# A change to a kernel

A Trainium2 kernel in raw Bass. Each change is traced through the code before it is run; then its result is given, and at the end why.

## The inputs

From the reference program:

~~~python
D_MODEL = 1024
BATCH = 1
SEQ = 1024
DEPTH = 1
DEC_BATCH = 8
DEC_SEQ = 1
PAST_LEN = 1024
PAGE_SIZE = 128
DIL_GROUPS = ((128, 1), (512, 4), (2048, 16))
N_GROUPS = len(DIL_GROUPS)
HEADS_PER_GROUP = 4
ATT_HEADS = N_GROUPS * HEADS_PER_GROUP
ATT_HEAD_DIM = 64
ATT_WIDTH = ATT_HEADS * ATT_HEAD_DIM
ATT_OUT_WIDTH = HEADS_PER_GROUP * ATT_HEAD_DIM
ALIBI_EXP = 8.0
DN_HEADS = 4
DN_HEAD_DIM = 128
DN_WIDTH = DN_HEADS * DN_HEAD_DIM
DN_CONV = 4
DN_CHUNK = 64
DT_MIN = 1e-3
DT_MAX = 1e-1
D_FF = 2816
FFN_CONV = 3
DEEPNORM_ALPHA = (2 * DEPTH) ** 0.25
DEEPNORM_BETA = (8 * DEPTH) ** -0.25
LN_EPS = 1e-5
RMS_EPS = 1e-6
OFF_DN_QKV = 3 * ATT_WIDTH
OFF_DN_Z = OFF_DN_QKV + 3 * DN_WIDTH
OFF_DN_BETA = OFF_DN_Z + DN_WIDTH
OFF_DN_A = OFF_DN_BETA + DN_HEADS
OFF_GATE = OFF_DN_A + DN_HEADS
IN_WIDTH = OFF_GATE + 2 * D_MODEL
kernel_name = 'hybrid_dilated_attn_gated_deltanet_convffn_deepnorm_step'
~~~

The reference program's inputs, by name, type and shape:

~~~text
x_prompt: float32 [1, 1024, 1024]
x_sample: float32 [8, 1, 1024]
cache_kv_w128: float32 [1, 8, 128, 2, 4, 64]
cache_kv_w512: float32 [1, 8, 512, 2, 4, 64]
cache_kv_w2048: float32 [1, 8, 1024, 2, 4, 64]
state_dn_conv: float32 [1, 8, 3, 1536]
state_dn_S: float32 [1, 8, 4, 128, 128]
state_ffn_conv: float32 [1, 8, 2, 2816]
w_in: float32 [1, 1024, 6408]
w_dn_conv: float32 [1, 4, 1536]
dn_a_log: float32 [1, 4]
dn_dt_bias: float32 [1, 4]
dn_onorm_w: float32 [1, 128]
w_att_out: float32 [1, 256, 1024]
w_dn_out: float32 [1, 512, 1024]
w_o: float32 [1, 1024, 1024]
ln1_g: float32 [1, 1024]
ln1_b: float32 [1, 1024]
w_up: float32 [1, 1024, 5632]
w_ffn_conv: float32 [1, 3, 2816]
b_ffn_conv: float32 [1, 2816]
w_down: float32 [1, 2816, 1024]
ln2_g: float32 [1, 1024]
ln2_b: float32 [1, 1024]
~~~

## The kernel

This version passes the check below. Parts that the changes do not touch are left out, as marked.

~~~python
import numpy as np
import concourse.bass as bass
from concourse import mybir
from collections import namedtuple
from contextlib import ExitStack
F32 = mybir.dt.float32
F32R = mybir.dt.float32r
ALU = mybir.AluOpType
ACT = mybir.ActivationFunctionType
AX = mybir.AxisListType
P = 128
D_MODEL, SEQ, SAMPLES = 1024, 1024, 8
# ... lines 13 to 17 left out
TOK = SEQ + SAMPLES
THIRDS = 3
TW = TOK // THIRDS
KT = D_MODEL // P
# ... lines 22 to 37 left out
TILES = SEQ // P
# ... lines 39 to 55 left out
PAIRS = KT // 2
# ... lines 57 to 72 left out
Later = namedtuple("Later", "sem spent")
def third(j):
    return slice(j * TW, (j + 1) * TW)
def build(nc, I, O):
    ctx = ExitStack()
    with ctx:
        def sem(name):
            return ctx.enter_context(nc.semaphore(name))
        def held(stack, name, shape, dt=F32):
            return stack.enter_context(nc.sbuf_tensor(name, shape, dt))
# ... lines 83 to 125 left out
        with middle:
# ... lines 127 to 157 left out
            part = ExitStack()
            with part:
                abuf = held(part, "abuf", [P, 3, 4, 66])
                amx = held(part, "amx", [P, 8, 4])
                ao = held(part, "ao", [P, 4, 64])
                of = held(part, "of", [P, 4, P])
                ATm = held(part, "ATm", [P, 2, 4 * P])
                us, XT, S = (held(part, n, [P, 4 * P]) for n in ("us", "XT", "S"))
                Xw, Loff, Yw = (held(part, n, [P, 4, HB]) for n in ("Xw", "Loff", "Yw"))
                LTq, XTq, Lo32, X, Y = (held(part, n, [P, 4, QB]) for n in ("LTq", "XTq", "Lo32", "X", "Y"))
                Lb = [held(part, f"Lb{n}", [P, 4, QB]) for n in range(2)]
                gT = held(part, "gT", [DN_H * TILES, P])
                qkt = held(part, "qkt", [P, 8, P])
                four = lambda ap: ap.rearrange("p (h k) -> p h k", h=4)
                XTf = four(XT[:])
            part = ExitStack()
            with part:
                sS = held(part, "sS", [P, DN_H, SAMPLES, P])
                sin = held(part, "sin", [P, 16, SAMPLES])
                s64 = held(part, "s64", [P, 6, 64])
                sdv = held(part, "sdv", [P, 2, 4, P])
                sdiag = held(part, "sdiag", [SAMPLES, 2, SAMPLES, DN_H])
                sof = held(part, "sof", [P, DN_H, SAMPLES])
        late = ExitStack()
        with late:
# ... lines 183 to 191 left out
            acc = held(late, "acc", [P, KT, TOK])
# ... lines 193 to 199 left out
            inv = held(late, "inv", [P, P])
            mt = ab[:, 0:TW]
            total, power = cc, gl
        with ExitStack() as part:
# ... lines 204 to 209 stand in the diff
        B7 = ctx.enter_context(nc.psum_tensor("B7", [P, 512], F32))
        consts_in, wba_in, wba_split = sem("consts_in"), sem("wba_in"), sem("wba_split")
        piece_in = [sem(f"piece_in{i}") for i in range(4)]
        x_in, state_in = piece_in, piece_in
# ... lines 214 to 238 left out
        ln_sq, ln_sum, ln_stat, ln_var, ln_root, ln_mean, ln_wide, ln_cent, ln_aff, h_high, h_low, ln_step = (
            sem(n) for n in ("ln_sq", "ln_sum", "ln_stat", "ln_var", "ln_root", "ln_mean", "ln_wide", "ln_cent", "ln_aff",
                             "h_high", "h_low", "ln_step"))
        fstate_in, f_zero, a_taken, f_step, f_gelu, f_prod = (
            sem(n) for n in ("fstate_in", "f_zero", "a_taken", "f_step", "f_gelu", "f_prod"))
        y_stored, ftail_stored = sem("y_stored"), sem("ftail_stored")
# ... lines 245 to 251 stand in the diff
        g_turned, g_stored, g_in = sem("g_turned"), sem("g_stored"), sem("g_in")
        decay_sum, decay_exp, decay_weighted = sem("decay_sum"), sem("decay_exp"), sem("decay_weighted")
        front_done = sem("front_done")
        squared, k_summed, k_rooted = sem("squared"), sem("k_summed"), sem("k_rooted")
# ... lines 256 to 263 left out
            sem("o_ready"), sem("s_ready"))
        o_squared, o_summed, o_rooted, on_ready, on_done, of_ready, of_high, of_low = (
            sem("o_squared"), sem("o_summed"), sem("o_rooted"), sem("on_ready"), sem("on_done"), sem("of_ready"),
            sem("of_high"), sem("of_low"))
        ae_ready, ae_exp, ao_ready, ao_done, ao_high, ao_low = (
# ... lines 269 to 274 stand in the diff
        q_low, first_low, hid_low_pool = Later(k_rooted, TILES), Later(o_rooted, TILES), Later(rs_ready, 2)
        s_sum, s_low_dve, w_sum, evicted, q_step = (
            Later(s, TILES) for s in (decay_weighted, at_ready, r_ready, o_summed, on_ready))
        quad_in, hid_out, res_saved = (Later(s, 16 * TILES) for s in (kq_in, v_in, dn_in))
        res_back = [Later(s, 16 * TILES) for s in (z_in, att_in, g_in)]
        hid_in = [Later(s, n) for s, n in ((dcst_in, 16), (ds_in, 16), (values_in, 80), (samp_in, 112), (kv_stored, 48), (squared, 2 * TILES))]
        def since(eng, s, n):
            eng.wait_ge(s.sem, n + s.spent)
# ... lines 283 to 303 left out
            def link(self, ins):
                self.n += 1
                ins.then_inc(self.s, 1)
                self.eng.wait_ge(self.s, self.base + self.n)
# ... lines 308 to 379 left out
        def mix_weights(f):
            if f < 2:
                return by_k(wh[:, f, :]), by_k(wl[:, f, :])
            c = (f // 2 - 1) * TW + f % 2 * P
            return hh[:, :, c:c + P], hl[:, :, c:c + P]
        def by_k(w):
            return w.rearrange("p (k c) -> p k c", c=P)
        def last_slices():
# ... lines 388 to 397 stand in the diff
                SUMMED[n] = s
        def two(q):
            return slice(2 * q, 2 * q + 2)
        LN_BANKS = ((B34[:, 0, :], B34[:, 1, :]), (B56[:, 0, :], B56[:, 1, :]), (B34[:, 0, :], B34[:, 1, :]))
        OPEN_A, OPEN_B = (U[:, 0, 0:TW], U[:, 2, 0:TW], U[:, 0, 0:TW]), (U[:, 1, 0:TW], B7[:, 0:TW], U[:, 2, 0:TW])
# ... lines 403 to 444 left out
        def _(sp):
# ... lines 446 to 531 left out
            def decays(t):
                sp.dma_start(ET[:].rearrange("p h q -> p (h q)"), g_scr[t:t + 1, :].to_broadcast([P, DN_H * P])).then_inc(
# ... lines 534 to 599 left out
            def x_of(f, n):
                sp.dma_start(acc[:, bass.ds(f, n), :], I["xT"][:, bass.ds(f, n), :]).then_inc(acc_in, 16)
# ... lines 602 to 627 left out
            def res_in(n, a, b):
                sp.dma_start(acc[:, a:b, :], res_scr[:, a:b, :]).then_inc(res_back[n].sem, 16)
            load(U_FFN + 2, 0)
            load(U_FFN + 3, 1)
            sp.wait_ge(ln_aff, THIRDS * PAIRS)
            sp.dma_start(res_scr, acc[:]).then_inc(res_saved.sem, 16)
# ... lines 634 to 677 left out
            for j in range(THIRDS):
                for q in range(PAIRS):
                    sp.wait_ge(ln_aff, (THIRDS + j) * PAIRS + q + 1)
                    sp.dma_start(O["y"][:, two(q), third(j)], acc[:, two(q), third(j)]).then_inc(y_stored, 16)
            sp.wait_ge(y_stored, 16 * THIRDS * PAIRS)
# ... lines 683 to 685 left out
        def _(pool):
            def low(u, par):
                pool.wait_ge(w_hi, u + 1)
                nc.gpsimd.tensor_tensor(wl[:, par, :], stage[:, par, :], wh[:, par, :].bitcast(F32),
                                        ALU.subtract).then_inc(w_lo, 1)
            def norm_root(t):
                pool.wait_ge(k_summed, t + 1)
# ... lines 693 to 700 left out
            nc.gpsimd.memset(phalf[:], 0.5).then_inc(half_set, 1)
            for u, par, _ in pairs(pool, 0, U_GATE):
                low(u, par)
            pool.wait_ge(half_set, 1)
# ... lines 705 to 721 left out
            def root(ln, j):
                pool.wait_ge(ln_var, ln * THIRDS + j + 1)
                nc.gpsimd.tensor_tensor(lst[0:SPOT, j, 8:12], lst[0:SPOT, j, 4:8], mhalf[0:SPOT, 0:SPOTS], ALU.pow).then_inc(
                    ln_root, 1)
            def h_lows(j, q):
                pool.wait_ge(h_high, j * PAIRS + q + 1)
                nc.gpsimd.tensor_tensor(hl[:, two(q), third(j)], acc[:, two(q), third(j)], hh[:, two(q), third(j)].bitcast(F32),
                                        ALU.subtract).then_inc(h_low, 1)
# ... lines 730 to 732 left out
            for f in range(2, KT):
                a, b = mix_weights(f)
                pool.wait_ge(w_hi, U_MIX + f + 1)
                nc.gpsimd.tensor_tensor(b, by_k(stage[:, f % 2, :]), a.bitcast(F32), ALU.subtract).then_inc(w_lo, 1)
            root(0, 0)
            root(0, 1)
            low(U_FFN, 0)
            low(U_FFN + 1, 1)
            for q in range(PAIRS):
# ... lines 742 to 744 left out
            root(0, 2)
# ... lines 746 to 749 left out
            def quad_low(w, p):
                since(pool, q_high, w * PRODUCTS + (p + 1))
                h, l = place(p)
                nc.gpsimd.tensor_tensor(l, SOURCE[p][0], fp(h), ALU.subtract).then_inc(q_low.sem, 1)
            def hidden_low(n, xs, k):
                since(pool, hid_high, n + 1)
                h, l, full = (t[:, k, :] for t in xs)
                nc.gpsimd.tensor_tensor(l, full, fp(h), ALU.subtract).then_inc(hid_low_pool.sem, 1)
# ... lines 758 to 767 left out
                if f < PIECES[-1]:
                    hidden_low(2 * KT + f, (xh, xl, xf), f)
                low(U_DOWN + KT + 2 + f, f % 2)
            for u in range(U_LAST + 1, U_QUAD):
                n = u - U_LAST - 1
# ... lines 773 to 780 stand in the diff
                hi, lo = x or (xh, xl)
                for n, (k, xk) in enumerate(ks):
                    w = slice(k * P, (k + 1) * P)
                    for m, (a, b) in enumerate(((wh, hi), (wl, hi), (wh, lo))):
                        ins = nc.tensor.matmul(dst, a[:, par, w], b[:, xk, third(j)],
# ... lines 786 to 788 left out
            def slice_start(u, par, j, n=KT):
                after(pe, taken, u * 3 + (j - 2))
                pe.wait_ge(w_lo, u + 1)
                return products(U[:, j, 0:TW], par, j, [(k, k) for k in range(n)], last=n == KT)
            def slice_rest(par, j, n):
                products(U[:, j, 0:TW], par, j, [(k, k) for k in range(n, KT)], first=False).then_inc(slice_done, 1)
            def unit_slice(u, par, j):
                slice_start(u, par, j).then_inc(slice_done, 1)
            ba_bank = (B34[0:16, 0, 0:TW], B34[0:16, 1, 0:TW], B56[0:16, 0, 0:TW])
            for k in range(KT):
# ... lines 799 to 801 left out
                for j in range(THIRDS):
                    nc.tensor.matmul(U[:, j, 0:TW], wh[:, 0, w], xh[:, k, third(j)], start=first, stop=False)
                if first:
                    pe.wait_ge(wba_split, 2)
                for j in range(THIRDS):
                    nc.tensor.matmul(ba_bank[j], wbr[:, k, :], xh[:, k, third(j)], start=first, stop=False)
                pe.wait_ge(w_lo, 1)
                for j in range(THIRDS):
                    nc.tensor.matmul(U[:, j, 0:TW], wl[:, 0, w], xh[:, k, third(j)], start=False, stop=False)
                pe.wait_ge(x_lo, k + 1)
                for j in range(THIRDS):
                    ins = nc.tensor.matmul(ba_bank[j], wbr[:, k, :], xl[:, k, third(j)], start=False, stop=last)
                if last:
                    ins.then_inc(ba_rows, 1)
                for j in range(THIRDS):
                    ins = nc.tensor.matmul(U[:, j, 0:TW], wh[:, 0, w], xl[:, k, third(j)], start=False, stop=last)
# ... lines 818 to 1070 left out
            nc.tensor.matmul(B34[:, 1, 64:128], s64[0:64, 1, 0:1].to_broadcast([64, P]), ident[0:64, 0:64], start=True,
# ... lines 1072 to 1082 left out
            for n in range(8):
# ... lines 1084 to 1088 left out
                for i in range(4):
                    col = h * SAMPLES + b0 + i
                    ins = nc.tensor.matmul(bank[:, i * P:(i + 1) * P], s64[:, 4, col:col + 1].to_broadcast([P, P]),
# ... lines 1092 to 1102 left out
            nc.tensor.matmul(B34[:, 1, 64:96], s64[0:32, 1, 1:2].to_broadcast([32, P]), ident[0:32, 0:32], start=True,
# ... lines 1104 to 1108 left out
            def branch(f, par, skip_wait):
                u = f + U_BRANCH
                pe.wait_ge(w_lo, u + 1)
                for j in range(THIRDS):
                    if not skip_wait:
                        pe.wait_ge(used, f * 3 + (j - 2))
                    products(U[:, j, 0:TW], par, j, [(k, k) for k in range(2)], (oh, ol))
                    products(dbank[j][:, 0:TW], par, j, [(k, k) for k in range(2, 6)], (oh, ol)).then_inc(slice_done, 1)
            for f in range(2):
                branch(f, f, f == 0)
            for f, par, _ in pairs(pe, 2, KT - 2):
                branch(f, par, False)
# ... lines 1121 to 1128 stand in the diff
                                               start=True, stop=True)
                ins.then_inc(ln_stat, 1)
                if j == 2:
                    pe.wait_ge(ln_cent, LN_CENTRED[ln])
                nc.tensor.matmul(spread[j][0][:, 0:TW], inv[:], total[:, third(j)], start=True, stop=True).then_inc(ln_mean, 1)
            def ln_spread(ln, j):
                pe.wait_ge(ln_root, ln * THIRDS + j + 1)
                for w in range(SPOTS):
                    ins = nc.tensor.matmul(spread[j][1][:, w * SPOT:(w + 1) * SPOT],
                                           lst[0:SPOT, j, 8 + w:9 + w].to_broadcast([SPOT, P]), ident[0:SPOT, 0:SPOT],
                                           start=True, stop=True)
                ins.then_inc(ln_wide, 1)
            def from_used(u, par, j, n, parts, ks):
                pe.wait_ge(used, n)
                pe.wait_ge(w_lo, u + 1)
                products(U[:, j, 0:TW], par, j, ks, parts).then_inc(slice_done, 1)
            all_k = [(k, k) for k in range(KT)]
            def mix_products(f, j, s, ks, first=True, last=True):
                a, b = mix_weights(f)
                for k in ks:
                    for m, (w, x) in enumerate(((a, xh), (b, xh), (a, xl))):
                        ins = nc.tensor.matmul(U[:, s % 3, 0:TW], w[:, k, :], x[:, k, third(j)],
# ... lines 1151 to 1176 left out
            def first_tile():
                pe.wait_ge(w_lo, U_FFN + 1)
                for j in range(THIRDS):
# ... lines 1180 to 1183 left out
                    for q in range(PAIRS):
                        pe.wait_ge(h_low, j * PAIRS + q + 1)
                        ffn_slice(OPEN_A[j], 0, j, slice(2 * q, 2 * q + 2), q == 0, q == PAIRS - 1)
# ... lines 1187 to 1197 left out
            def plain_tile(u):
                pe.wait_ge(a_taken, THIRDS)
                pe.wait_ge(w_lo, u + 1)
                for j in range(THIRDS):
                    if j:
                        pe.wait_ge(f_prod, THIRDS + 2 * j - 1)
                    products(U[:, j, 0:TW], 0, j, all_k, (hh, hl)).then_inc(slice_done, 1)
                for j in range(THIRDS):
                    pe.wait_ge(a_taken, THIRDS + j + 1)
                    pe.wait_ge(w_lo, u + 2)
                    products(U[:, j, 0:TW], 1, j, all_k, (hh, hl)).then_inc(slice_done, 1)
# ... lines 1209 to 1286 left out
        def _(act):
# ... lines 1288 to 1290 left out
            act.dma_start(bac[:], I["bac"].to_broadcast([P, 2, DN_H])).then_inc(consts_in, 16)
            def high(u, par):
                act.wait_ge(w_in[par], (u - par) * 8 + 16)
                after(act, slice_done, u * 3 - 3)
                nc.scalar.activation(wh[:, par, :], stage[:, par, :], ACT.Copy).then_inc(w_hi, 1)
            def take(u, j, dst):
                act.wait_ge(slice_done, u * 3 + (j + 1))
                nc.scalar.activation(dst, U[:, j, 0:TW], ACT.Copy).then_inc(taken, 1)
            high(0, 0)
            for i, (a, b) in enumerate(X_PIECES):
                act.wait_ge(x_in[i], 16)
                for k in range(a, b):
                    nc.scalar.activation(xh[:, k, :], xraw[:, k, :], ACT.Copy).then_inc(x_hi, 1)
                if i == 0:
                    act.wait_ge(wba_in, 16)
                    nc.scalar.activation(wbr[:, :, 0:8], wba[:], ACT.Copy).then_inc(wba_split, 1)
# ... lines 1307 to 1320 left out
            for b, par, g, n, prev, kind in blocks_of(act):
# ... lines 1322 to 1336 left out
                nc.scalar.activation(vtok[:, par, :], B7[:, 0:256], ACT.Copy).then_inc(v_taken, 1)
# ... lines 1338 to 1353 left out
                nc.scalar.activation(dst, src, ACT.Copy).then_inc(pt_taken, 1)
# ... lines 1355 to 1370 left out
            def quarter(u, par, j, c):
                if c == 5:
# ... lines 1373 to 1375 left out
                    nc.scalar.activation(gth[:, par, third(j)], U[:, j, 0:TW], ACT.Tanh, scale=0.5).then_inc(taken, 1)
# ... lines 1377 to 1383 left out
            nc.scalar.activation(flat[:, 2048:2304], B7[0:SAMPLES, 0:256], ACT.Copy).then_inc(samp_act, 1)
            act.wait_ge(samp_act, 1)
            nc.scalar.activation(sq[:, :, 0, :], sq[:, :, 0, :], ACT.Copy, scale=HD ** -0.5).then_inc(samp_act, 1)
# ... lines 1387 to 1389 left out
            nc.scalar.activation(qb[:, 2, :], B34[:, 1, 0:256], ACT.Copy).then_inc(samp_act, 1)
            beside.run(S_FILLS[1])
            act.wait_ge(cf_pe, 1)
            nc.scalar.activation(gT[:], B56[0:DN_H * TILES, 0, 0:P], ACT.Copy).then_inc(g_turned, 1)
# ... lines 1394 to 1397 left out
            nc.scalar.activation(onh[:], cst[:, C_ON:C_ON + 1], ACT.Copy, scale=0.5).then_inc(cf_act, 1)
# ... lines 1399 to 1404 left out
            def decay_of(t):
# ... lines 1406 to 1409 left out
                ins.then_inc(decay_exp, 1)
            def squares(t):
# ... lines 1412 to 1420 left out
            nc.scalar.activation(oh[:, 0:2, SEQ:TOK], osp, ACT.Copy).then_inc(ao_high, 1)
# ... lines 1422 to 1431 left out
            def update_of(t):
                act.wait_ge(u_done, t + 1)
                nc.scalar.activation(us[:], B34[:, 0, :], ACT.Copy, scale=-1.0).then_inc(u_taken, 1)
# ... lines 1435 to 1447 left out
            def out_squares(t):
                act.wait_ge(o_ready, t + 1)
                nc.scalar.activation(sqq[:], of[:], ACT.Square).then_inc(o_squared, 1)
            def out_high(t):
                act.wait_ge(of_ready, t + 1)
                nc.scalar.activation(oh[:, 2:6, t * P:(t + 1) * P], of[:], ACT.Copy).then_inc(of_high, 1)
# ... lines 1454 to 1458 left out
            for i, u, units in tiles():
# ... lines 1460 to 1477 left out
                for lv in range(LEVELS):
                    act.wait_ge(y_done, i * LEVELS + (lv + 1))
                    if lv < LEVELS - 1:
                        nc.scalar.activation(Y[:], four(B56[:, 1, 0:4 * QB]), ACT.Copy).then_inc(y_taken, 1)
                    else:
                        nc.scalar.activation(Yw[HI], four(B56[HI, 1, 0:4 * HB]), ACT.Copy).then_inc(y_taken, 1)
# ... lines 1484 to 1515 left out
                nc.scalar.activation(oh[:, 0:2, i * P:(i + 1) * P], B34[:, 0, 0:256].rearrange(
                    "p (n k) -> p n k", n=2), ACT.Copy).then_inc(ao_high, 1)
                if i + 1 < TILES:
                    squares(i + 1)
# ... lines 1520 to 1533 left out
            nc.scalar.activation(oh[:, 2:6, SEQ:TOK], sof[:], ACT.Copy).then_inc(of_high, 1)
            def merge_high(f):
                for j in range(THIRDS):
                    act.wait_ge(merged, f * 3 + (j + 1))
                    nc.scalar.activation(xh[:, bass.ds(f, 1), third(j)].squeeze(1), cc[:, third(j)], ACT.Copy,
                                         scale=0.5).then_inc(m_high, 1)
            for f, par, _ in pairs(act, 0, KT):
                high(f + (U_BRANCH + 1), 1 - par)
                merge_high(f)
            def square(f, j, s, count):
                act.wait_ge(used, count)
# ... lines 1545 to 1551 stand in the diff
                                               bias=cst[:, b + f:b + f + 1], scale=cst[:, g + f:g + f + 1])
                ins.then_inc(ln_aff, 1)
                if ln == 0:
                    act.wait_ge(ln_aff, j * PAIRS + q + 1)
                    act.wait_ge(slice_done, MIX_SLICE + 2 * KT + 4 + 2 * j)
                    nc.scalar.activation(hh[:, two(q), third(j)], acc[:, two(q), third(j)], ACT.Copy).then_inc(h_high, 1)
            def mix_high(f):
                act.wait_ge(w_in[f % 2], (U_MIX + f - f % 2) * 8 + 16)
                nc.scalar.activation(mix_weights(f)[0], by_k(stage[:, f % 2, :]), ACT.Copy).then_inc(w_hi, 1)
            def ffn_high(n):
                act.wait_ge(w_in[n], U_FFN * 8 + 16)
                act.wait_ge(slice_done, MIX_SLICE + 2 * KT + n + 1)
                nc.scalar.activation(wh[:, n, :], stage[:, n, :], ACT.Copy).then_inc(w_hi, 1)
# ... lines 1565 to 1576 left out
            def open_copy(j):
                act.wait_ge(slice_done, U_FFN * 3 + 2 * j + 1)
                nc.scalar.activation(ab[:, 2 + j * TW:2 + (j + 1) * TW], OPEN_A[j], ACT.Copy).then_inc(a_taken, 1)
            open_copy(0)
            for q in range(PAIRS - 1):
                affine(0, 2, q)
            open_copy(1)
            affine(0, 2, PAIRS - 1)
# ... lines 1585 to 1587 left out
            def plain_copy(j):
                act.wait_ge(slice_done, (U_FFN + 2) * 3 + (j + 1))
                nc.scalar.activation(ab[:, 2 + j * TW:2 + (j + 1) * TW], U[:, j, 0:TW], ACT.Copy).then_inc(a_taken, 1)
            def s_highs(n, i):
                since(act, s_sum, n)
                nc.scalar.activation(s_of(xh, i), s_of(xf, i), ACT.Copy).then_inc(s_high.sem, 1)
            def quad_high(w, p):
# ... lines 1595 to 1598 left out
                if isinstance(w, int) and w == 0:
                    if SLOT[p] < 4:
                        act.wait_ge(slice_done, (U_FFN + 3 + SLOT[p] // 2) * 3)
                    else:
                        since(act, res_saved, 16)
                        act.wait_ge(h_low, THIRDS * PAIRS)
                else:
                    since(act, p_done, w * PRODUCTS + (p + 1 - PRODUCTS))
                nc.scalar.activation(place(p)[0], SOURCE[p][0], ACT.Copy).then_inc(q_high.sem, 1)
            def hidden_high(xs, k):
                nc.scalar.activation(xs[0][:, k, :], xs[2][:, k, :], ACT.Copy).then_inc(hid_high.sem, 1)
            def p1_copy(w):
                since(act, p_done, w * PRODUCTS + 1)
                since(act, evicted, w * EVICTS - 5)
                nc.scalar.activation(p1[:], BANK_X, ACT.Copy).then_inc(p1_taken.sem, 1)
# ... lines 1614 to 1645 left out
            for x in range(2):
                act.wait_ge(w_in[x], (U_DOWN * 8) + 16)
                since(act, p_done, FINAL * PRODUCTS + 2 + 3 * x)
                nc.scalar.activation(wh[:, x, :], stage[:, x, :], ACT.Copy).then_inc(w_hi, 1)
# ... lines 1650 to 1667 left out
            for u in range(U_LAST + 1, U_QUAD):
                n = u - U_LAST - 1
                if n < 2:
                    act.wait_ge(w_in[u % 2], (u - u % 2) * 8 + 16)
                elif n % 2 == 0:
                    act.wait_ge(last_in[n // 2 - 1], 16)
# ... lines 1674 to 1685 stand in the diff
        def _(dve):
            nc.vector.memset(pre[:, 0, 0:3], 0.0).then_inc(zeroed, 1)
            nc.vector.memset(pre[:, 1, 0:3], 0.0).then_inc(conv_out, 1)
            nc.vector.memset(babuf[:], 0.0).then_inc(zeroed, 1)
            dve.wait_ge(wba_in, 16)
            dve.wait_ge(wba_split, 1)
            nc.vector.tensor_tensor(wbr[:, :, 8:16], wba[:], wbr[:, :, 0:8].bitcast(F32), ALU.subtract).then_inc(
                wba_split, 1)
            for k in range(KT):
                dve.wait_ge(x_hi, k + 1)
                nc.vector.tensor_tensor(xl[:, k, :], xraw[:, k, :], xh[:, k, :].bitcast(F32),
                                        ALU.subtract).then_inc(x_lo, 1)
            dve.wait_ge(ba_rows, 1)
            for j in range(THIRDS):
                src = (B34[0:16, 0, 0:TW], B34[0:16, 1, 0:TW], B56[0:16, 0, 0:TW])[j]
                ins = nc.vector.tensor_copy(cb[0:16, third(j)], src)
# ... lines 1702 to 1712 left out
            st.link(nc.vector.tensor_tensor(babuf[:, 1], babuf[:, 1], bac[:, 1, :].unsqueeze(1).to_broadcast(
# ... lines 1714 to 1723 left out
            st.link(nc.vector.scalar_tensor_tensor(babuf[:, 1], babuf[:, 1], -1.0, bac[:, 0, :].unsqueeze(1)
                                                   .to_broadcast([P, 9, DN_H]), ALU.mult, ALU.mult))
# ... lines 1726 to 1730 left out
            def sample_conv():
                tap = lambda i: cst[:, C_DNW:C_FFW].rearrange("p (f i) -> p f i", i=4)[:, :, i].unsqueeze(2).to_broadcast(
# ... lines 1733 to 1809 left out
            for n, (t, m) in enumerate(CACHED):
# ... lines 1811 to 1814 left out
                if n == 0:
                    dve.wait_ge(cf_act, 1)
                    st.link(nc.vector.tensor_copy(cf[:, 0, 0:32], B7[:, 0:32]))
                    nc.vector.tensor_tensor(cf[:, 3, 0:32], B7[:, 32:64], cf[:, 0, 0:32], ALU.subtract).then_inc(cf_dve, 1)
# ... lines 1819 to 1859 left out
            nc.vector.tensor_tensor(ol[:, 0:2, SEQ:TOK], B34[:, 1, 0:2 * SAMPLES].rearrange("p (n b) -> p n b", n=2),
                                    oh[:, 0:2, SEQ:TOK].bitcast(F32), ALU.subtract).then_inc(ao_low, 1)
# ... lines 1862 to 1877 left out
            def key_norms(t):
                dve.wait_ge(squared, t * 2 + 1)
                dn.link(nc.vector.tensor_reduce(small(0), sqk[:], AX.X, ALU.add))
                nc.vector.tensor_scalar(small(1), small(0), RMS_EPS, None, ALU.add).then_inc(k_summed, 1)
                dve.wait_ge(k_summed, t + 1)
# ... lines 1883 to 1889 left out
            def masks(t):
                eg, ekd = coefs(t)[1], coefs(t)[3]
                dve.wait_ge(decay_exp, t + 1)
# ... lines 1893 to 1913 left out
            def residual(t):
# ... lines 1915 to 1918 left out
                nc.vector.tensor_tensor(heads4(us[:]), heads4(us[:]), vp[:, t % 2], ALU.subtract).then_inc(r_ready, 1)
# ... lines 1920 to 1927 left out
            def out_norms(t):
                dve.wait_ge(o_squared, t + 1)
# ... lines 1930 to 1939 left out
            def out_low(t):
                dve.wait_ge(of_high, t + 1)
                nc.vector.tensor_tensor(ol[:, 2:6, t * P:(t + 1) * P], of[:], oh[:, 2:6, t * P:(t + 1) * P].bitcast(F32),
                                        ALU.subtract).then_inc(of_low, 1)
            key_norms(0)
            for i, _, _ in tiles():
# ... lines 1946 to 1960 left out
                for lv in range(LEVELS):
# ... lines 1962 to 1985 left out
                    if lv == 0:
# ... lines 1987 to 1991 left out
                        nc.vector.tensor_tensor(amx[:, 1:4, :], abuf[:, :, :, 65], amx[:, 0, :].unsqueeze(1)
                                                .to_broadcast([P, 3, 4]), ALU.subtract).then_inc(ae_ready, 1)
# ... lines 1994 to 2017 left out
                nc.vector.tensor_tensor(ol[:, 0:2, i * P:(i + 1) * P], B34[:, 0, 0:256].rearrange(
                    "p (n k) -> p n k", n=2), oh[:, 0:2, i * P:(i + 1) * P].bitcast(F32), ALU.subtract).then_inc(ao_low, 1)
# ... lines 2020 to 2070 left out
            nc.vector.tensor_tensor(ol[:, 2:6, SEQ:TOK], sof[:], oh[:, 2:6, SEQ:TOK].bitcast(F32),
                                    ALU.subtract).then_inc(of_low, 1)
# ... lines 2073 to 2075 left out
            for f, par, i in pairs(dve, 0, KT):
                dve.wait_ge(gates_in[par], (f - par) * 8 + 16)
                after(dve, m_low, f * 3)
                for j in range(THIRDS):
                    dve.wait_ge(slice_done, (f + U_BRANCH) * 3 + (j + 1))
                    nc.vector.scalar_tensor_tensor(cc[:, third(j)], gates[:, par, 0, third(j)], 1.0,
                                                   U[:, j, 0:TW], ALU.add, ALU.mult)
                    dve.wait_ge(merged, f * 3 + j)
                    nc.vector.scalar_tensor_tensor(mt, gates[:, par, 1, third(j)], 1.0,
                                                   dbank[j][:, 0:TW], ALU.add, ALU.mult).then_inc(used, 1)
                    dve.wait_ge(used, f * 3 + (j + 1))
                    nc.vector.tensor_tensor(cc[:, third(j)], cc[:, third(j)], mt, ALU.add).then_inc(merged, 1)
                for j in range(THIRDS):
                    dve.wait_ge(m_high, f * 3 + (j + 1))
                    x = (slice(None), bass.ds(f, 1), third(j))
                    nc.vector.scalar_tensor_tensor(xl[x].squeeze(1), cc[:, third(j)], 0.5, xh[x].squeeze(1).bitcast(F32),
                                                   ALU.mult, ALU.subtract).then_inc(m_low, 1)
            ls = Steps(dve, ln_step)
            spread = LN_BANKS
            def ln_sums(f, j, s, count, squares):
                if f == 0:
# ... lines 2097 to 2103 stand in the diff
                    ins.then_inc(ln_sum, 1)
                else:
                    ls.link(ins)
            def ln_moments(ln, j):
                dve.wait_ge(ln_stat, ln * THIRDS + j + 1)
                mean, var, scratch = lst[0:SPOT, j, 0:4], lst[0:SPOT, j, 4:8], lst[0:SPOT, j, 8:12]
                ls.link(nc.vector.tensor_copy(lst[0:SPOT, j, 0:8], B7[0:SPOT, 8 * j:8 * j + 8]))
                ls.link(nc.vector.tensor_tensor(scratch, mean, mean, ALU.mult))
                nc.vector.scalar_tensor_tensor(var, var, LN_EPS, scratch, ALU.add, ALU.subtract).then_inc(ln_var, 1)
            def spread_of(ln, j, n):
                return spread[j][n][:, 0:TW].unsqueeze(1).to_broadcast([P, 2, TW])
            def ln_shift(ln, j, q):
                dve.wait_ge(ln_mean, ln * THIRDS + j + 1)
                a = acc[:, two(q), third(j)]
                ls.link(nc.vector.tensor_tensor(a, a, spread_of(ln, j, 0), ALU.subtract))
            def ln_scale(ln, j, q):
                dve.wait_ge(ln_wide, ln * THIRDS + j + 1)
                a = acc[:, two(q), third(j)]
                nc.vector.tensor_tensor(a, a, spread_of(ln, j, 1), ALU.mult).then_inc(ln_cent, 1)
            def ln_centre(ln, j, q):
                ln_shift(ln, j, q)
                ln_scale(ln, j, q)
            nc.vector.memset(inv[:], 1.0 / D_MODEL)
            dve.wait_ge(acc_in, 16 * (KT - 1))
            for f, j, s in mix_slices():
# ... lines 2129 to 2131 left out
                a = acc[:, f, third(j)]
                nc.vector.scalar_tensor_tensor(a, a, ALPHA, U[:, s % 3, 0:TW], ALU.mult, ALU.add).then_inc(used, 1)
                ln_sums(f, j, s, MIX_USED + s + 1, s + 1)
                for pair in MIX_PAIRS.get(s, ()):
                    ln_centre(0, *pair)
            ln_moments(0, 2)
            ln_centre(0, 1, 3)
            nc.vector.memset(ab[:, 0:2], 0.0).then_inc(f_zero, 1)
            nc.vector.memset(fs_pad[:], 0.0).then_inc(f_prod, THIRDS)
            for q in range(PAIRS):
                ln_centre(0, 2, q)
# ... lines 2143 to 2166 left out
            def plain_gate(F):
                dve.wait_ge(f_gelu, F + 1)
                for j in range(THIRDS):
                    dve.wait_ge(slice_done, (U_FFN + 2 * F) * 3 + (2 * j + 2 if F == 0 else 3 + j + 1))
                    g = OPEN_B[j] if F == 0 else U[:, j, 0:TW]
                    nc.vector.tensor_tensor(cc[:, third(j)], gl[:, third(j)], g, ALU.mult).then_inc(f_prod, 1)
            def s_sums():
                dve.wait_ge(ln_aff, THIRDS * PAIRS)
# ... lines 2175 to 2179 left out
                nc.vector.tensor_tensor(s2, s1, a11, ALU.subtract).then_inc(s_sum.sem, 1)
                since(dve, s_sum, 2)
                nc.vector.tensor_tensor(s4, a12, s2, ALU.subtract).then_inc(s_sum.sem, 1)
                nc.vector.tensor_tensor(s3, a11, a21, ALU.subtract).then_inc(s_sum.sem, 1)
            def s_lows(n, i):
                since(dve, s_high, n)
                since(dve, s_sum, 4)
                nc.vector.tensor_tensor(s_of(xl, i), s_of(xf, i), fp(s_of(xh, i)), ALU.subtract).then_inc(s_low_dve.sem, 1)
            def weight_sums(w):
                since(dve, quad_in, w * 32 + 32)
                if isinstance(w, int) and w == 1:
                    since(dve, first_low, PRODUCTS)
                elif not isinstance(w, int) or w > 1:
                    since(dve, q_low, w * PRODUCTS - PRODUCTS)
                nc.vector.tensor_tensor(T1, B12, B11, ALU.subtract).then_inc(w_sum.sem, 1)
                since(dve, w_sum, w * 4 + 1)
                nc.vector.tensor_tensor(T2, B22, T1, ALU.subtract).then_inc(w_sum.sem, 1)
                nc.vector.tensor_tensor(T3, B22, B12, ALU.subtract).then_inc(w_sum.sem, 1)
                since(dve, w_sum, w * 4 + 2)
                nc.vector.tensor_tensor(T4, B21, T2, ALU.subtract).then_inc(w_sum.sem, 1)
            def first_weight_low(p):
                since(dve, q_high, OPENING.index(p) + 1)
                h, l = place(p)
                nc.vector.tensor_tensor(l, SOURCE[p][0], fp(h), ALU.subtract).then_inc(first_low.sem, 1)
# ... lines 2204 to 2247 left out
            dve.wait_ge(h_low, THIRDS * PAIRS)
            since(dve, s_sum, 4)
            weight_sums(0)
# ... lines 2251 to 2259 left out
            for w in windows(dve, FINAL - 2, 2):
                if isinstance(w, int) and w == 1:
# ... lines 2262 to 2267 left out
                    weight_sums(2)
                elif isinstance(w, int):
# ... lines 2270 to 2278 left out
                    weight_sums(w + 1)
                else:
                    quad_conv(w - 1)
                    from_y(w)
# ... lines 2283 to 2290 stand in the diff
                since(dve, hid_high, n + 1)
                nc.vector.tensor_tensor(xl[:, k, :], xf[:, k, :], fp(xh[:, k, :]), ALU.subtract).then_inc(hid_low_dve.sem, 1)
            quad_conv(FINAL - 1)
            from_y(FINAL)
# ... lines 2295 to 2303 left out
            def down_sums(u0, f, scale):
                for j in range(THIRDS):
                    dve.wait_ge(slice_done, (f + u0) * 3 + (j + 1))
                    a = acc[:, bass.ds(f, 1), third(j)].squeeze(1)
                    nc.vector.scalar_tensor_tensor(a, a, scale, U[:, j, 0:TW], ALU.mult, ALU.add).then_inc(used, 1)
# ... lines 2309 to 2328 left out
            for j, f, s in last_slices():
                dve.wait_ge(slice_done, 3 * U_LAST + s + 1)
                a = acc[:, f, third(j)]
                if s in (10, 17):
                    ln_moments(1, s // 16)
                nc.vector.tensor_tensor(a, a, U[:, s % 3, 0:TW], ALU.add).then_inc(used, 1)
                for n in LAST_SUMS.get(s, (s - 1,) if s > 5 else ()):
# ... lines 2336 to 2346 stand in the diff
    g = lambda n: np.asarray(x[n])
    out = {}
    xs = np.concatenate([g("x_prompt")[0], g("x_sample")[:, 0]], 0)
    out["xT"] = np.ascontiguousarray(xs.T.reshape(KT, P, TOK).transpose(1, 0, 2))
# ... lines 2351 to 2465 left out
    ins = {name[3:]: nc.dram_tensor(name, a.shape, mybir.dt.from_np(a.dtype), kind="ExternalInput").ap()
           for name, a in arrays.items()}
# ... lines 2468 to 2472 left out
~~~

## The check

Each version is built for the chip and then run in the instruction-level simulator with its race detector on. The run must end, and the outputs must be finite and agree with the reference within bounds. A version can fail by a data race, a semaphore race, a deadlock, NaN or inf, wrong values, a read of memory that it has not written, or a refusal by the build. The simulator fills memory that was never written with NaN and refuses most reads of bytes that still belong to an earlier tile. The race detector takes semaphore waits and drains, with what follows from them, as order. Queue order serves between TensorE's matmuls and transposes, except in the row-tile case below; on another engine it does not order a compute instruction's write after an earlier compute instruction's read, whatever the distance. It also counts as data races, when nothing orders them, two engines on one PSUM bank and 32-partition quadrant, reads included; two matmuls from different row tiles of one tiling mode into one bank and quadrant; and two Pool instructions in which different Q7 cores both read or both write the same 16 partitions, the cores being counted from each operand's start partition. A wait on an engine's compute instruction covers its earlier compute instructions. Most reads of SBUF or PSUM bytes last written under another tensor's name are refused, padding included.

## Change 1, to the kernel above

~~~diff
--- before.py
+++ after.py
@@ -204,6 +204,7 @@
             dwh = held(part, "dwh", [P, KT - 1, PIECES[-1] * P], F32R)
             dwl = held(part, "dwl", [P, KT - 1, PIECES[-1] * P], F32R)
             dws = held(part, "dws", [P, KT - 3, PIECES[-1] * P])
+            lnc = held(part, "lnc", [P, 3, TW])
         U = ctx.enter_context(nc.psum_tensor("U", [P, 3, 512], F32))
         B34 = ctx.enter_context(nc.psum_tensor("B34", [P, 2, 512], F32))
         B56 = ctx.enter_context(nc.psum_tensor("B56", [P, 2, 512], F32))
@@ -245,7 +246,7 @@
         last_in = [sem(f"last_in{n}") for n in range(3)]
         ds_in, ds_pe, ds_act, ds_dve, ds_scaled, ds_prod, ds_new, ds_o = (
             sem(n) for n in ("ds_in", "ds_pe", "ds_act", "ds_dve", "ds_scaled", "ds_prod", "ds_new", "ds_o"))
-        half_set = sem("half_set")
+        half_set, ln_total = sem("half_set"), sem("ln_total")
         values_in = sem("values_in")
         ss_ready, rs_ready = sem("ss_ready"), sem("rs_ready")
         cf_pe, cf_dve, cf_act = sem("cf_pe"), sem("cf_dve"), sem("cf_act")
@@ -269,6 +270,7 @@
             sem("ae_ready"), sem("ae_exp"), sem("ao_ready"), sem("ao_done"), sem("ao_high"), sem("ao_low"))
         gate_stored, dn_step, shifted, state_stored = (
             [sem("gate_stored0"), sem("gate_stored1")], sem("dn_step"), sem("shifted"), sem("state_stored"))
+        spread_copied, pool_shift, pool_cent = (Later(s, TILES) for s in (k_summed, decay_exp, o_squared))
         p_done = Later(front_done, TILES)
         q_high, p1_taken, s_high = (Later(s, TILES) for s in (kd_ready, vp_ready, qs_taken))
         hid_high, hid_low_dve = (Later(s, TILES + 1) for s in (of_high, of_ready))
@@ -388,10 +390,11 @@
             for j in range(THIRDS):
                 for f in range(KT):
                     yield j, f, j * KT + f
-        LAST_PAIRS = {13: ((0, 0),), 14: ((0, 1),), 16: ((0, 2), (0, 3)), 19: ((1, 0),), 20: ((1, 1),), 21: ((1, 2),)}
+        LAST_PAIRS = {13: ((0, 0),), 14: ((0, 1),), 16: ((0, 2), (0, 3)), 19: ((1, 0),)}
         LAST_AFFINE = {14: ((0, 0),), 15: ((0, 1),), 17: ((0, 2), (0, 3)), 20: ((1, 0),), 21: ((1, 1),), 22: ((1, 2),)}
         LN_CENTRED = (PAIRS, THIRDS * PAIRS + PAIRS)
-        LAST_SUMS = {5: (0, 1), 6: (2, 3), 7: (4, 5), 8: (6, 7), 15: (14, 15), 16: (), 22: (21, 22), 23: (23,)}
+        LAST_SUMS = {5: (0, 1), 6: (2, 3), 7: (4, 5), 8: (6, 7), 15: (14, 15), 16: (), 21: (20, 21), 22: (22,), 23: (23,)}
+        POOL_PAIRS = PAIRS - 1
         SUMMED = {}
         for s in range(5, 3 * KT):
             for n in LAST_SUMS.get(s, (s - 1,)):
@@ -773,8 +776,22 @@
                 pool.wait_ge(w_hi, u + 1)
                 src = stage[:, u % 2, 0:PIECES[-1] * P] if n < 2 else dws[:, n - 2, :]
                 nc.gpsimd.tensor_tensor(dwl[:, n, :], src, dwh[:, n, :].bitcast(F32), ALU.subtract).then_inc(w_lo, 1)
-            for j in range(THIRDS):
-                root(1, j)
+            root(1, 0)
+            root(1, 1)
+            def shift_beside(n, j, q, c):
+                a = acc[:, two(q), third(j)]
+                nc.gpsimd.tensor_tensor(a, a, lnc[:, c, :].unsqueeze(1).to_broadcast([P, 2, TW]), ALU.subtract).then_inc(
+                    pool_shift.sem, 1)
+                since(pool, pool_shift, n)
+                return a
+            since(pool, spread_copied, 2)
+            for q in range(1, PAIRS):
+                a = shift_beside(q, 1, q, 0)
+                nc.gpsimd.tensor_tensor(a, a, lnc[:, 1, :].unsqueeze(1).to_broadcast([P, 2, TW]), ALU.mult).then_inc(
+                    pool_cent.sem, 1)
+            root(1, 2)
+            since(pool, spread_copied, 3)
+            shift_beside(PAIRS, 2, PAIRS - 1, 2)
         @block.tensor
         def _(pe):
             def products(dst, par, j, ks, x=None, first=True, last=True):
@@ -1121,8 +1138,11 @@
             pe.wait_ge(m_low, 3 * KT - 3)
             spread = LN_BANKS
             def ln_stats(ln, j):
-                pe.wait_ge(ln_sum, ln * THIRDS + j + 1)
+                if ln == 1 and j == 2:
+                    pe.wait_ge(ln_total, 1)
                 for n, src in enumerate((total, power)):
+                    if n == 1 or not (ln == 1 and j == 2):
+                        pe.wait_ge(ln_sum, ln * THIRDS + j + 1)
                     for w in range(SPOTS):
                         a, c = j * TW + w * SPOT, 8 * j + n * SPOTS + w
                         ins = nc.tensor.matmul(B7[0:SPOT, c:c + 1], src[:, a:a + SPOT], cst[:, C_INV:C_INV + 1],
@@ -1545,7 +1565,10 @@
                 dst = power[:, third(j)] if f == 0 else ab[:, s % 3 * TW:(s % 3 + 1) * TW]
                 nc.scalar.activation(dst, acc[:, f, third(j)], ACT.Square).then_inc(ln_sq, 1)
             def affine(ln, j, q):
-                act.wait_ge(ln_cent, (ln * THIRDS + j) * PAIRS + q + 1)
+                if ln == 1 and j == 1 and q > 0:
+                    since(act, pool_cent, q)
+                else:
+                    act.wait_ge(ln_cent, (ln * THIRDS + j) * PAIRS + q + 1 - (POOL_PAIRS if ln == 1 and j == 2 else 0))
                 for f in (2 * q, 2 * q + 1):
                     g, b = (C_G1, C_B1) if ln == 0 else (C_G2, C_B2)
                     ins = nc.scalar.activation(acc[:, f, third(j)], acc[:, f, third(j)], ACT.Identity,
@@ -1674,12 +1697,20 @@
                 src = stage[:, u % 2, 0:PIECES[-1] * P] if n < 2 else dws[:, n - 2, :]
                 nc.scalar.activation(dwh[:, n, :], src, ACT.Copy).then_inc(w_hi, 1)
             act.wait_ge(f_prod, (FT + 1) * THIRDS)
+            def spread_copy(j, n):
+                act.wait_ge((ln_mean, ln_wide)[n], THIRDS + j + 1)
+                nc.scalar.activation(lnc[:, 2 * (j - 1) + n, :], LN_BANKS[j][n][:, 0:TW], ACT.Copy).then_inc(
+                    spread_copied.sem, 1)
             for j, f, s in last_slices():
+                if s == 19:
+                    spread_copy(1, 0)
+                    spread_copy(1, 1)
                 n = s if f < 4 else max(s, SUMMED[s - 3] + 1)
                 square(f, j, s, LAST_USED - 3 * KT + n + 1)
                 for pair in LAST_AFFINE.get(s, ()):
                     affine(1, *pair)
             affine(1, 1, PAIRS - 1)
+            spread_copy(2, 0)
             for q in range(PAIRS):
                 affine(1, 2, q)
         @block.vector
@@ -2097,7 +2128,11 @@
                     return
                 dve.wait_ge(used, count)
                 a, t, p = acc[:, f, third(j)], total[:, third(j)], power[:, third(j)]
-                ls.link(nc.vector.tensor_tensor(t, acc[:, 0, third(j)] if f == 1 else t, a, ALU.add))
+                ins = nc.vector.tensor_tensor(t, acc[:, 0, third(j)] if f == 1 else t, a, ALU.add)
+                if squares == 2 * THIRDS * KT:
+                    ins.then_inc(ln_total, 1)
+                else:
+                    ls.link(ins)
                 dve.wait_ge(ln_sq, squares)
                 ins = nc.vector.tensor_tensor(p, p, ab[:, s % 3 * TW:(s % 3 + 1) * TW], ALU.add)
                 if f == KT - 1:
@@ -2283,8 +2318,8 @@
                     quad_gate(w - 1)
                     first_values(w)
                     first_gates(w)
+                    weight_sums(w + 1)
                     second_gates(w)
-                    weight_sums(w + 1)
                     second_values(w)
                 end_gates(w)
             def hidden_low(n, k):
@@ -2336,11 +2371,12 @@
                     ln_sums(n % KT, n // KT, n, LAST_USED - 3 * KT + n + 1, THIRDS * KT + n + 1)
                 for pair in LAST_PAIRS.get(s, ()):
                     ln_centre(1, *pair)
-            ln_centre(1, 1, PAIRS - 1)
             ln_moments(1, 2)
-            for q in range(PAIRS):
+            for q in range(PAIRS - 1):
                 ln_shift(1, 2, q)
             for q in range(PAIRS):
+                if q == PAIRS - 1:
+                    since(dve, pool_shift, PAIRS)
                 ln_scale(1, 2, q)
 def layout(x):
     f = np.float32
~~~

### Trace

1. Hunks in diff order.
 - SBUF: `lnc` [P, 3, TW], 3*344*4 = 4128 bytes per partition, follows `dws` in the last `part`.
 - New semaphore `ln_total`.
 - `spread_copied`, `pool_shift`, `pool_cent` reuse `k_summed`, `decay_exp`, `o_squared`, each with base TILES = 8.
 - `LAST_PAIRS` loses (1,1) and (1,2). `LAST_SUMS` changes at 21 and 22. `POOL_PAIRS` = 3.
 - Pool: `root(1, j)` is split. It shifts and scales `acc` pairs 1 to 3 of third 1, and shifts pair 3 of third 2.
 - PE: `ln_stats` for (1, 2) starts on `ln_total`, then waits `ln_sum` before `power`.
 - ACT: `affine` waits change; `spread_copy` reads `LN_BANKS` into `lnc` before square 19 and before the last affines.
 - DVE: the last total increments `ln_total` instead of linking; `weight_sums(w + 1)` moves ahead of `second_gates(w)`; the tail drops `ln_centre(1, 1, 3)` and one shift, and waits `pool_shift`.

2. Placement of `lnc`. The `part` block opens after `late` closes, so its bytes overlay earlier tensors of that base. If PIECES[-1] is 6 (22 hidden tiles as 8, 8, 6), `dwh` and `dwl` take 21504 bytes each and `dws` 15360, so `lnc` spans 58368 to 62496 of that base. The tensors there belong to lines 183 to 191, which are left out. Whether a live tensor is overlaid cannot be settled from the printed lines. Under its own name the order is sound: ACT writes rows 0, 1, 2 and Pool reads after `since(pool, spread_copied, 2)` and `3`.

3. Index of `lnc`. `2 * (j - 1) + n` gives 0 and 1 for third 1 (mean, scale) and 2 for the mean of third 2. Pool reads `c` = 0, then row 1, then `c` = 2. These match. Pool operands are all SBUF, as the Trainium skill's PSUM page requires of GpSimd.

4. Reused semaphores. `key_norms` increments `k_summed` once per tile (waits `t + 1`). `out_squares(t)` increments `o_squared` once, and `decays`' consumer waits `decay_exp` at `t + 1`. Bases of 8 fit the printed increments; other users in left-out lines are not visible. Pool's own shift counts are 1, 2, 3, then PAIRS = 4, and DVE waits for 4.

5. Counts of `ln_cent`. The first normalisation leaves 12, third 0 brings 16, DVE's (1,1,0) brings 17, and third 2 brings 18 to 21. `affine(1,1,0)` waits (3+1)*4+1 = 17. `affine(1,2,q)` waits 20+q+1-3 = 18+q. `affine(1,1,q>0)` waits `pool_cent` at q, which Pool raises for q = 1, 2, 3. `LN_CENTRED[1]` = 16 still means that third 0 has left B34. All agree.

6. Does the shifted sum list stall? At s = 21 DVE takes sums 20 and 21 and needs square 21, `ln_sq` 24+22 = 46. ACT's square 21 waits for `used` of max(21, SUMMED[18]+1) = max(21, 20) = 21, raised before those sums. Between squares 20 and 21 stands only `affine(1,1,0)` at s = 20, satisfied by DVE's s = 19. Square 22 has `max(22, SUMMED[19]+1 = 21)`, and square 23 has `max(23, 22)`. Before square 22, `affine(1,1,1)` needs Pool, which needs the copies made before square 19. No cycle. The `ab` slots stay protected: 22 % 3 = 1 last held square 19, summed at s = 20.

7. `ln_total`. The condition `squares == 2 * THIRDS * KT` is 48, true only for n = 23 in the second pass. One increment meets `pe.wait_ge(ln_total, 1)`, and the PE waits `ln_sum` 6 before the power columns. The last addition needs no later link, since no later DVE instruction touches `total`, and DVE's later writes of `acc` follow `ln_mean` 6, behind the PE's wait for `ln_total`.

8. `spread_copy` at s = 19 against DVE. `LN_BANKS[1]` is `(B56[:, 0, :], B56[:, 1, :])`. ACT executes `nc.scalar.activation(lnc[...], LN_BANKS[j][n][:, 0:TW], ACT.Copy)` after waits on `ln_mean` 5 and `ln_wide` 5. DVE at s = 19 runs `ln_centre(1, 1, 0)` from `LAST_PAIRS`: `ln_shift` reads B56 bank 0 after `ln_mean` 5, and `ln_scale` reads bank 1 after `ln_wide` 5. Is either side ordered behind the other?

9. ACT before DVE? DVE's last wait on ACT before `ln_centre(1,1,0)` is in the sums of s = 19, which by the default `(s - 1,)` are those of n = 18, with `ln_sq` 24+18+1 = 43. That count is raised by square 18. The spread copies stand between square 18 and square 19, so the count covers neither copy. DVE waits for `spread_copied` nowhere.

10. DVE before ACT? ACT's last wait on DVE before the copies is square 18, with `used` count of n = 18, or the earlier affines of third 0. `ln_mean` 5 and `ln_wide` 5 come from the PE and descend from `ln_moments(1, 1)` at s = 17. None follows DVE's centring at s = 19. The two reads of bank 0 on all 128 partitions are therefore unordered, and so are those of bank 1. The Trainium skill's PSUM page says that ScalarE and VectorE on one bank and quadrant collide, reads against reads included, with wrong data returned; the check counts this as a data race.

11. Third 2 repeats it. `spread_copy(2, 0)` reads B34 bank 0 after `ln_mean` 6, while DVE's `ln_shift(1, 2, q)` for q = 0 to 2 reads B34 bank 0 after the same `ln_mean` 6. ACT's preceding `affine(1, 1, 3)` waits only on Pool. DVE waits `pool_shift` 4 only before its last scale, after those shifts. Nothing separates them.

12. Pool against others on `acc`. Pool writes pairs 1 to 3 of third 1. ACT's squares of those rows and DVE's sums precede `ln_sum` 5, on which the means depend. ACT then reads through `pool_cent`. Pair 3 of third 2 is shifted after `spread_copied` 3, behind `ln_mean` 6, which follows `ln_total`, the last total. The squares precede it too: `spread_copy(2, 0)` comes after all of ACT's squares. This closes.

13. `weight_sums(w + 1)` ahead of `second_gates(w)`. It now waits `quad_in` and `q_low` at w*PRODUCTS earlier in DVE's order. The lows of window w rest on `p_done` of window w-1, through `quad_high`. Whether ACT places something dependent on `second_gates(w)` before those highs is in left-out lines, so no stall is shown.

14. Ranking. The placement of `lnc` and the `weight_sums` move stay open for want of printed lines. The B56 collision follows from printed waits and does not depend on schedule: ACT's copy and DVE's centring of (1,1,0) share banks without any edge. The B34 case follows later. The forecast is a data race on a PSUM bank, met in the second normalisation near s = 19.

Verdict before the run: it fails with a data race (chance of passing: 6 in 100).

### Result

The version failed with a data race.

~~~text
PsumBankConflict: PSUM bank conflict (core 0): DVE READ(B56) and the earlier Activation READ(B56) both use PSUM bank 5, partitions 0-31, and nothing orders them: the earlier instruction is Activation instruction #1047 and engine DVE is only synchronized with Activation instructions through #1046.
Prior Instruction I-11340 : ACT Activation wait:S[ln_mean]>=5 out=[dt.float32@lnc_set:[[1032, 128], [1, 344]]] in=[dt.float32@B56_set:[[1024, 128], [1, 344]], 0, 1, 0] func=ActivationFunctionType.Copy  update:S[k_summed]++1
Current Instruction I-14493 : DVE TensorTensor wait:S[ln_mean]>=5 out=[dt.float32@acc_set+344:[[8256, 128], [1032, 2], [1, 344]]] in=[dt.float32@acc_set+344:[[8256, 128], [1032, 2], [1, 344]], dt.float32@B56_set:[[1024, 128], [0, 2], [1, 344]]] op=AluOpType.subtract  update:S[ln_step]++1
~~~

## Trying a fix

Steps 8 to 10 found this: Activation #1047 is `spread_copy(1, 0)`, covered by DVE only through #1046; both read B56, bank 5, after `ln_mean` 5. Step 11 names the B34 twin. DVE must wait for `spread_copied` 2 and 3, since Pool already needs the copies.

~~~diff
--- before.py
+++ after.py
@@ -2370,7 +2370,10 @@
                 for n in LAST_SUMS.get(s, (s - 1,) if s > 5 else ()):
                     ln_sums(n % KT, n // KT, n, LAST_USED - 3 * KT + n + 1, THIRDS * KT + n + 1)
+                if s == 19:
+                    since(dve, spread_copied, 2)
                 for pair in LAST_PAIRS.get(s, ()):
                     ln_centre(1, *pair)
             ln_moments(1, 2)
+            since(dve, spread_copied, 3)
             for q in range(PAIRS - 1):
                 ln_shift(1, 2, q)
~~~

The wait for 2 covers both B56 copies, which need only square 18 and third 1's statistics, not DVE's centring. The wait for 3 covers the B34 copy and follows `ln_moments(1, 2)`, so Pool's last root is not held back; neither wait closes a cycle. The counts rest on a base of 8. The remaining risk is `lnc` over bytes whose earlier owners are not printed, or a race in the tail that the first message hid. Chance of passing: 80 in 100.

The patched version passed the check.

The pass confirms the cure: both copies of B56 and the copy of B34 now come before DVE's reads. Neither wait was tested alone, and the patched version was not run on a chip. The wait for 2 also holds the shift, which needs only the first copy. The wait for 3 gives up an overlap: DVE's last shifts stand behind `affine(1, 1, PAIRS - 1)`, and so behind Pool's work on third 1.

## Why change 1 failed

The deciding rule is the check's, and the Trainium skill's PSUM page has it too: two engines on one bank and quadrant collide, reads against reads included. Before the change the printed lines have only DVE read these banks for the centring, so no order between readers was needed. On a chip, reads that overlap raise `PSUM_COLLISION`, the run ends with status 1004, and the readers mostly get wrong data. That overlap was not run.

The trace in hindsight. Steps 8 to 10 decided it.

Step 10 is false in "`ln_mean` 5 and `ln_wide` 5 come from the PE and descend from `ln_moments(1, 1)` at s = 17". Only `ln_wide` 5 does, through `ln_root` and `ln_var`. `ln_mean` 5 follows `ln_sum` 5, raised by the sums of n = 15 at s = 15. The step's conclusion stands.

Step 11's B34 race was real by the printed waits, though no run reported it; the patched version orders that pair too.

The placement of `lnc` (step 2, resting on left-out lines and a guessed PIECES[-1]) and the `weight_sums` move (step 13) remain in the patched version, so the simulator accepts both.

To carry over. When a second engine starts copying a PSUM bank that another engine also reads after the same producer count, look for an order between the two reads, direct or through other engines, wherever they share a 32-partition quadrant; a shared wait on the producer gives none.
